# First virtual tile's weighted sum of gathered up-rows moved from the tensor engine to the vector engine, with the plan, the semaphores and the bank handover adjusted

A Trainium2 kernel in raw Bass, reviewed for correctness before it was run.

## The reference

~~~python
import jax, jax.numpy as jnp
from jax import lax
import numpy as np
D_MODEL = 1024
BATCH = 1
SEQ = 512
DEPTH = 1
DEC_BATCH = 1
DEC_SEQ = 32
PAST_LEN = 256
CHUNK = 64
RET_HEADS = 4
RET_HEAD_DIM = 128
RET_WIDTH = RET_HEADS * RET_HEAD_DIM
CONV_WIDTH = D_MODEL - RET_WIDTH
MIX_WIDTH = RET_WIDTH + CONV_WIDTH
IN_WIDTH = 4 * RET_WIDTH + 2 * CONV_WIDTH
CONV_KERNEL = 31
ROPE_BASE = 10000.0
PEER_HEADS = 8
PEER_KEYS = 128
PEER_EXPERTS = PEER_KEYS * PEER_KEYS
PEER_TOPK = 16
PEER_KEY_DIM = 128
PEER_BLOCK = 256
EPS = 1e-6
kernel_name = 'retention_conformer_peer_stream'
def _rmsnorm(x, gain):
    xf = x.astype(jnp.float32)
    y = xf * lax.rsqrt(jnp.mean(xf * xf, axis=-1, keepdims=True) + EPS)
    return (y * gain.astype(jnp.float32)).astype(x.dtype)
def _rotary(t, pos):
    half = t.shape[-1] // 2
    inv_freq = ROPE_BASE ** (-jnp.arange(half, dtype=jnp.float32) / half)
    ang = pos[:, None] * inv_freq[None, :]
    cos, sin = jnp.cos(ang), jnp.sin(ang)
    t1, t2 = t[..., :half], t[..., half:]
    return jnp.concatenate([t1 * cos - t2 * sin, t1 * sin + t2 * cos], axis=-1)
def _retention_decays():
    return jnp.log1p(-jnp.exp2(-5.0 - jnp.arange(RET_HEADS, dtype=jnp.float32)))
def _retention_block(q, k, v, s, log_gamma):
    L = q.shape[2]
    idx = jnp.arange(L, dtype=jnp.float32)
    diff = idx[:, None] - idx[None, :]
    causal = diff >= 0
    decay = jnp.where(causal[None], jnp.exp(log_gamma[:, None, None] * jnp.where(causal, diff, 0.0)[None]), 0.0)
    scores = jnp.einsum('bhld,bhmd->bhlm', q, k) * decay[None]
    cross = jnp.exp(log_gamma[:, None] * (idx[None, :] + 1.0))
    out = (jnp.einsum('bhlm,bhme->bhle', scores, v)
           + jnp.einsum('bhld,bhde->bhle', q, s) * cross[None, :, :, None])
    k_w = k * jnp.exp(log_gamma[:, None] * (L - 1.0 - idx[None, :]))[None, :, :, None]
    s_new = jnp.exp(log_gamma * L)[None, :, None, None] * s + jnp.einsum('bhld,bhle->bhde', k_w, v)
    return out, s_new
def _token_mixers(h, pos, ret_state, conv_buf, w_in, ret_gn_gain, conv_dw, conv_dw_bias,
                  conv_ln_gain, conv_ln_bias, w_out):
    B, L, _ = h.shape
    z = h @ w_in
    q, k, v, g, a, b = jnp.split(
        z, [RET_WIDTH, 2 * RET_WIDTH, 3 * RET_WIDTH, 4 * RET_WIDTH, 4 * RET_WIDTH + CONV_WIDTH], axis=-1)
    def heads(t):
        return t.reshape(B, L, RET_HEADS, RET_HEAD_DIM).transpose(0, 2, 1, 3).astype(jnp.float32)
    q = _rotary(heads(q), pos)
    k = _rotary(heads(k), pos) * (RET_HEAD_DIM ** -0.5)
    v = heads(v)
    blk = min(CHUNK, L)
    n_blk = L // blk
    def to_blocks(t):
        return t.reshape(B, RET_HEADS, n_blk, blk, RET_HEAD_DIM).transpose(2, 0, 1, 3, 4)
    log_gamma = _retention_decays()
    def step(s, qkv):
        o_blk, s = _retention_block(qkv[0], qkv[1], qkv[2], s, log_gamma)
        return s, o_blk
    s_new, o = lax.scan(step, ret_state.astype(jnp.float32), (to_blocks(q), to_blocks(k), to_blocks(v)))
    o = o.transpose(1, 2, 0, 3, 4).reshape(B, RET_HEADS, L, RET_HEAD_DIM)
    oc = o - jnp.mean(o, axis=-1, keepdims=True)
    o = oc * lax.rsqrt(jnp.mean(oc * oc, axis=-1, keepdims=True) + EPS)
    o = o.transpose(0, 2, 1, 3).reshape(B, L, RET_WIDTH) * ret_gn_gain.astype(jnp.float32)
    y_ret = jax.nn.silu(g.astype(jnp.float32)) * o
    u = a * jax.nn.sigmoid(b)
    ext = jnp.concatenate([conv_buf.astype(u.dtype), u], axis=1)
    c = lax.conv_general_dilated(ext, conv_dw[:, None, :].astype(u.dtype), window_strides=(1,),
                                 padding='VALID', dimension_numbers=('NWC', 'WIO', 'NWC'),
                                 feature_group_count=CONV_WIDTH)
    c = c.astype(jnp.float32) + conv_dw_bias.astype(jnp.float32)
    cm = c - jnp.mean(c, axis=-1, keepdims=True)
    c = (cm * lax.rsqrt(jnp.mean(cm * cm, axis=-1, keepdims=True) + EPS)
         * conv_ln_gain.astype(jnp.float32) + conv_ln_bias.astype(jnp.float32))
    y_conv = jax.nn.silu(c)
    y = jnp.concatenate([y_ret, y_conv], axis=-1).astype(h.dtype) @ w_out
    new_buf = ext[:, ext.shape[1] - (CONV_KERNEL - 1):]
    return y, s_new.astype(h.dtype), new_buf
def _peer(x2d, peer_query, peer_sub_keys, peer_down, peer_up):
    T, D = x2d.shape
    n_blocks = -(-T // PEER_BLOCK)
    xp = jnp.pad(x2d, ((0, n_blocks * PEER_BLOCK - T), (0, 0)))
    keys = peer_sub_keys.astype(jnp.float32)
    def block(xb):
        P = xb.shape[0]
        qry = (xb @ peer_query).reshape(P, PEER_HEADS, 2, PEER_KEY_DIM).astype(jnp.float32)
        scores = jnp.einsum('phsd,hsnd->phsn', qry, keys)
        top_s, top_i = lax.top_k(scores, PEER_TOPK)
        cand = top_s[:, :, 0, :, None] + top_s[:, :, 1, None, :]
        best_s, best_c = lax.top_k(cand.reshape(P, PEER_HEADS, PEER_TOPK * PEER_TOPK), PEER_TOPK)
        ia = jnp.take_along_axis(top_i[:, :, 0], best_c // PEER_TOPK, axis=-1)
        ib = jnp.take_along_axis(top_i[:, :, 1], best_c % PEER_TOPK, axis=-1)
        expert = (ia * PEER_KEYS + ib).reshape(P, PEER_HEADS * PEER_TOPK)
        gate = jax.nn.softmax(best_s, axis=-1).reshape(P, PEER_HEADS * PEER_TOPK)
        u_rows = peer_down[expert]
        act = jax.nn.gelu(jnp.einsum('pd,ped->pe', xb, u_rows).astype(jnp.float32))
        v_rows = peer_up[expert]
        return jnp.einsum('pe,ped->pd', (gate * act).astype(xb.dtype), v_rows)
    out = lax.map(block, xp.reshape(n_blocks, PEER_BLOCK, D))
    return out.reshape(n_blocks * PEER_BLOCK, D)[:T]
def _layer(x, pos, ret_state, conv_buf, norm_mix, w_in, ret_gn_gain, conv_dw, conv_dw_bias,
           conv_ln_gain, conv_ln_bias, w_out, norm_ffn, peer_query, peer_sub_keys, peer_down, peer_up):
    y, s_new, buf_new = _token_mixers(_rmsnorm(x, norm_mix), pos, ret_state, conv_buf, w_in, ret_gn_gain,
                                      conv_dw, conv_dw_bias, conv_ln_gain, conv_ln_bias, w_out)
    x = x + y
    h = _rmsnorm(x, norm_ffn)
    x = x + _peer(h.reshape(-1, x.shape[-1]), peer_query, peer_sub_keys, peer_down, peer_up).reshape(x.shape)
    return x, s_new, buf_new
def setup_inputs(seed: int = 0) -> dict:
    key = jax.random.key(seed)
    ks = jax.random.split(key, 20)
    f32 = jnp.float32
    nrm = lambda k, shape, scale: scale * jax.random.normal(k, shape, f32)
    return {
        'x_prompt': nrm(ks[0], (BATCH, SEQ, D_MODEL), 1.0),
        'x_sample': nrm(ks[1], (DEC_BATCH, DEC_SEQ, D_MODEL), 1.0),
        'state_retention': nrm(ks[2], (DEPTH, DEC_BATCH, RET_HEADS, RET_HEAD_DIM, RET_HEAD_DIM), 1.0),
        'state_conv': nrm(ks[3], (DEPTH, DEC_BATCH, CONV_KERNEL - 1, CONV_WIDTH), 0.5),
        'norm_mix': 1.0 + nrm(ks[4], (DEPTH, D_MODEL), 0.02),
        'w_in': nrm(ks[5], (DEPTH, D_MODEL, IN_WIDTH), D_MODEL ** -0.5),
        'ret_gn_gain': 1.0 + nrm(ks[6], (DEPTH, RET_WIDTH), 0.02),
        'conv_dw': nrm(ks[7], (DEPTH, CONV_KERNEL, CONV_WIDTH), CONV_KERNEL ** -0.5),
        'conv_dw_bias': nrm(ks[8], (DEPTH, CONV_WIDTH), 0.02),
        'conv_ln_gain': 1.0 + nrm(ks[9], (DEPTH, CONV_WIDTH), 0.02),
        'conv_ln_bias': nrm(ks[10], (DEPTH, CONV_WIDTH), 0.02),
        'w_out': nrm(ks[11], (DEPTH, MIX_WIDTH, D_MODEL), MIX_WIDTH ** -0.5),
        'norm_ffn': 1.0 + nrm(ks[12], (DEPTH, D_MODEL), 0.02),
        'peer_query': nrm(ks[13], (DEPTH, D_MODEL, PEER_HEADS * 2 * PEER_KEY_DIM), D_MODEL ** -0.5),
        'peer_sub_keys': nrm(ks[14], (DEPTH, PEER_HEADS, 2, PEER_KEYS, PEER_KEY_DIM), PEER_KEY_DIM ** -0.5),
        'peer_down': nrm(ks[15], (DEPTH, PEER_EXPERTS, D_MODEL), D_MODEL ** -0.5),
        'peer_up': nrm(ks[16], (DEPTH, PEER_EXPERTS, D_MODEL), PEER_HEADS ** -0.5),
        'norm_final': 1.0 + nrm(ks[17], (D_MODEL,), 0.02),
    }
def reference(x_prompt, x_sample, state_retention, state_conv, norm_mix, w_in, ret_gn_gain, conv_dw,
              conv_dw_bias, conv_ln_gain, conv_ln_bias, w_out, norm_ffn, peer_query, peer_sub_keys,
              peer_down, peer_up, norm_final):
    bp, lp, _ = x_prompt.shape
    ls = x_sample.shape[1]
    pos_p = jnp.arange(lp, dtype=jnp.float32)
    pos_s = PAST_LEN + jnp.arange(ls, dtype=jnp.float32)
    ret0 = jnp.zeros((bp, RET_HEADS, RET_HEAD_DIM, RET_HEAD_DIM), x_prompt.dtype)
    conv0 = jnp.zeros((bp, CONV_KERNEL - 1, CONV_WIDTH), x_prompt.dtype)
    xp, xs = x_prompt, x_sample
    ret_p, ret_s, conv_p, conv_s = [], [], [], []
    for l in range(DEPTH):
        weights = (norm_mix[l], w_in[l], ret_gn_gain[l], conv_dw[l], conv_dw_bias[l], conv_ln_gain[l],
                   conv_ln_bias[l], w_out[l], norm_ffn[l], peer_query[l], peer_sub_keys[l],
                   peer_down[l], peer_up[l])
        xp, r, c = _layer(xp, pos_p, ret0, conv0, *weights)
        ret_p.append(r)
        conv_p.append(c)
        xs, r, c = _layer(xs, pos_s, state_retention[l], state_conv[l], *weights)
        ret_s.append(r)
        conv_s.append(c)
    y_prompt = _rmsnorm(xp, norm_final)
    y_sample = _rmsnorm(xs, norm_final)
    return (y_prompt, y_sample, jnp.stack(ret_p), jnp.stack(ret_s), jnp.stack(conv_p), jnp.stack(conv_s))
_drawn_inputs = setup_inputs
def setup_inputs(seed=0):
    import zlib
    import numpy as np
    out = dict(_drawn_inputs(seed))
    spreads = {}
    factors = {'ret_gn_gain': 39.269,
     'conv_ln_gain': 35.795,
     'conv_ln_bias': 33.03,
     'norm_final': 24.163,
     'norm_ffn': 17.891}
    for name, (base, spread) in spreads.items():
        noise = np.random.default_rng([zlib.crc32(name.encode()), seed]).standard_normal(out[name].shape)
        drawn = base * np.exp(spread * noise) if base else spread * noise
        out[name] = __import__('jax').numpy.asarray(drawn.astype(out[name].dtype))
    for name, factor in factors.items():
        out[name] = (out[name] * factor).astype(out[name].dtype)
    return out
~~~

## The kernel before

This version passed the check below.

Parts that the change does not touch are left out, as marked.

~~~python
import math
from contextlib import ExitStack
import numpy as np
import concourse.bass as bass
from concourse import mybir
FP32 = mybir.dt.float32
U32 = mybir.dt.uint32
ALU = mybir.AluOpType
ACT = mybir.ActivationFunctionType
AX = mybir.AxisListType
P = 128
D = 1024
KD = D // P
SEQ, DEC = 512, 32
T = SEQ + DEC
TILES = SEQ // P + 1
ROWS = [P] * (SEQ // P) + [DEC]
SAMPLE = TILES - 1
PAST = 256
HEADS, HD = 4, 128
RW = HEADS * HD
CW = D - RW
CT = CW // P
TAPS = 31
PAD = TAPS - 1
SEC = 512
SECTIONS = (4 * RW + 2 * CW + D) // SEC
S_Q, S_K, S_V, S_G, S_A, S_B, S_OUT = 0, 1, 2, 3, 4, 5, 6
WEIGHT_ORDER = [S_A, S_B, S_Q, S_K, S_G, S_V, S_OUT, S_OUT + 1]
WSLOTS = 3
PH, KEYS, TOPK = 8, 128, 16
EXPERTS = KEYS * KEYS
FOLDED = P // DEC
HT = TILES - 1
VT = HT * PH + PH // FOLDED
HEAD_W = KD * 2 * KEYS
EPS = 1e-6
LOWEST = -3.0e38
SLOTS = 11
GATES = 4
GROUP = 4
GROUPS = TOPK // GROUP
DIAGS = 8
BUFS = HT
PROJ = 6
def shape_constants():
# ... lines 47 to 58 left out
    diff = i[None, :] - i[:, None]
    scale = HD ** -0.5
    decay = np.zeros((P, HEADS, P), f)
    cross = np.zeros((P, HEADS, P), f)
    key_decay = np.zeros((P, 2, HEADS), f)
    for h in range(HEADS):
        decay[:, h] = np.where(diff >= 0, np.exp(log_gamma[h] * np.maximum(diff, 0)), 0.0) * scale
        cross[:, h] = np.exp(log_gamma[h] * (i + 1.0))[None, :]
        key_decay[:, 0, h] = np.exp(log_gamma[h] * (P - 1.0 - i)) * scale
        key_decay[:DEC, 1, h] = np.exp(log_gamma[h] * (DEC - 1.0 - i[:DEC])) * scale
    ident = np.eye(P, dtype=f)
    fold = (np.arange(P)[:, None] % DEC == np.arange(P)[None, :]).astype(f)
# ... lines 71 to 74 left out
C_TRIG = 0
C_DECAY = C_TRIG + TILES * HD
C_CROSS = C_DECAY + HEADS * P
C_KDEC = C_CROSS + HEADS * P
C_IDENT = C_KDEC + 2 * HEADS
C_FOLD = C_IDENT + P
C_IOTA = C_FOLD + P
C_WIDTH = C_IOTA + TOPK
G_MIX = 0
G_RET = G_MIX + KD
G_BIAS = G_RET + HEADS
G_LNG = G_BIAS + CT
G_LNB = G_LNG + CT
G_TAPS = G_LNB + CT
G_WIDTH = G_TAPS + CT * TAPS
def gammas(length):
    return [float(np.exp(np.log1p(-np.exp2(-5.0 - h)) * length)) for h in range(HEADS)]
EXT = PAD + SEQ + PAD + DEC
WIDE = EXT - PAD
HALF = T // 2
BLOCKS = ((0, P), (P, T))
def plan():
# ... lines 97 to 99 left out
        return [("ret_qT", t), ("ret_kT", t)]
    def scores(t):
        return [("ret_scores", t)]
    def out(t):
        return [("ret_out", t), ("ret_state", t)]
    def back(t):
        return [("ret_yT", t)]
    def mix(t, i):
        return [("mix_out", t, i)]
    def turn(kind, t):
        return [(kind, t, 0), (kind, t, 1)]
    def query(t):
        return [("query", t)]
    def keys(t):
        return [("scores", t)]
    def sums(vt, g):
        return [("sum", vt, g)]
    def blocks(kind):
        return [(kind, b) for b in range(len(BLOCKS))]
    def glu(s, *parts):
        return [("glu", s, c, i) for c, i in parts]
    late = [(c, i) for c in (2, 3) for i in range(2)]
    order = turn("norm_t", 0) + turn("norm_t", 1) + turn("norm_t", 2) + glu(S_A, (0, 0), (1, 0)) + turn("norm_t", 3)
    order += turn("norm_t", SAMPLE) + glu(S_A, (0, 1), (1, 1)) + glu(S_B, (0, 0), (0, 1), (1, 0), (1, 1))
    order += glu(S_A, *late) + glu(S_B, *late) + rows(S_Q, *range(TILES)) + rows(S_K, *range(TILES)) + rows(S_G, 0)
    order += blocks("ln_mean") + rows(S_G, 1) + blocks("ln_var") + rows(S_G, 2, 3, SAMPLE)
    order += rows(S_V, 0) + head(0) + rows(S_V, 1) + scores(0) + head(1) + out(0) + rows(S_V, 2) + scores(1) + back(0)
    order += mix(0, 0) + out(1) + head(2) + mix(0, 1) + scores(2) + back(1) + rows(S_V, 3) + turn("ffn_t", 0)
    order += query(0) + keys(0) + out(2) + head(3) + rows(S_V, SAMPLE) + scores(3) + mix(1, 0) + back(2) + mix(1, 1)
    order += out(3) + head(4) + scores(4) + turn("ffn_t", 1) + query(1) + keys(1) + back(3) + out(4) + mix(2, 0)
    order += back(4) + mix(2, 1) + sums(0, 0) + mix(3, 0) + turn("ffn_t", 2) + query(2) + mix(3, 1) + sums(0, 1)
    order += keys(2) + mix(4, 0) + turn("ffn_t", 3) + query(3) + sums(0, 2) + mix(4, 1) + keys(3) + sums(0, 3)
    return order + turn("ffn_t", 4) + query(4) + sums(1, 0) + keys(4) + sums(1, 1)
PLAN = plan()
BY = {"norm_t": "dve", "glu": "act", "qkvg": "act", "ln_mean": "dve", "ln_var": "dve", "ret_qT": "act", "ret_kT": "act",
      "ret_scores": "dve", "ret_out": "dve", "ret_state": "dve", "ret_yT": "act", "mix_out": "dve", "ffn_t": "act",
      "query": "act", "scores": "dve"}
JOBS = [name for name in PLAN if name[0] != "sum"]
JOB = {name: n for n, name in enumerate(JOBS)}
EMPTIED = {name: sum(BY[other[0]] == BY[name[0]] for other in JOBS[:n + 1]) for name, n in JOB.items()}
BANKS = 8
SUM_BANKS = 4
Q_BANKS = SUM_BANKS
FIRST_SUM = JOB[("ffn_t", 0, 0)]
BANK = {name: n % BANKS if n < FIRST_SUM else SUM_BANKS + (n - FIRST_SUM) % (BANKS - SUM_BANKS)
        for name, n in JOB.items()}
BEFORE = {name: [other for other in JOBS[:n] if BANK[other] == BANK[name]][-1:] for name, n in JOB.items()}
BEFORE_SUMS = [[name for name in JOBS if BANK[name] == b][-1] for b in range(SUM_BANKS)]
OPENING = [0, 1, 2, 3, 4, 5, 6, 0, 1, 2, 3, 7, 8, 9, 10]
CYCLE = [4, 5, 6, 0, 1, 2, 3, 7, 8, 9, 10]
SLOT = OPENING + [CYCLE[n % SLOTS] for n in range(VT * TOPK - len(OPENING))]
PLACE = [6, 7, 4, 5, 8, 9, 10, 0, 1, 2, 3]
TURN = [SLOT[:n + 1].count(slot) for n, slot in enumerate(SLOT)]
FORMER = [max((m for m in range(max(0, n - SLOTS), n) if SLOT[m] == slot), default=None)
          for n, slot in enumerate(SLOT)]
def build(nc, x_prompt, x_sample, state_ret, conv_state, weights, head_weights, params, consts, gain_ffn, gain_final,
          experts, y_prompt, y_sample, ret_prompt, ret_sample, conv_prompt, conv_sample):
    ctx = ExitStack()
    with ctx:
        def sb(name, shape, dt=FP32):
            return ctx.enter_context(nc.sbuf_tensor(name, shape, dt))
        def sem(name):
            return ctx.enter_context(nc.semaphore(name))
# ... lines 163 to 166 left out
        ring_rows = arena[:, :].rearrange("p (s d) -> p s d", s=SLOTS)
        xs = sb("xs", [P, TILES, D])
        hn = sb("hn", [P, TILES, D])
        scratch = hn[:, 2:TILES, :].rearrange("p t d -> p (t d)")
# ... lines 171 to 225 left out
        codes_f = sb("codes_f", [P, 4, TOPK])
        best_s = sb("best_s", [P, BUFS, TOPK])
        best_i = sb("best_i", [P, TOPK], U32)
        picked = sb("picked", [P, 2, TOPK])
        expert = sb("expert", [P, BUFS, TOPK], U32)
        neg_max = sb("neg_max", [P, BUFS])
        gate = sb("gate", [P, BUFS, TOPK])
        gate_sum = sb("gate_sum", [P, BUFS])
        gate_scale = sb("gate_scale", [P, BUFS])
        dots = sb("dots", [P, 2, TOPK])
        gl = sb("gl", [P, 2, TOPK])
        weight = sb("weight", [P, 2, TOPK])
        ps = ctx.enter_context(nc.psum_tensor("ps", [P, 8, SEC], FP32))
        def bank(name):
            return ps[:, BANK[name], :]
        def rows_of(n):
            return ring_rows[:, PLACE[SLOT[n]]]
        s_x = [sem(f"s_x{t}") for t in range(TILES)]
# ... lines 244 to 295 left out
        def _(sp):
            def x_rows(t):
                rows = x_prompt[t * P:(t + 1) * P, :] if t < SAMPLE else x_sample
                sp.dma_start(xs[0:ROWS[t], t, :], rows).then_inc(s_x[t], 16)
            def weight_rows(s):
                n = WEIGHT_ORDER.index(s)
# ... lines 302 to 350 left out
            for t in range(TILES):
                sp.wait_ge(s_yout, t + 1)
                out = y_prompt[t * P:(t + 1) * P, :] if t < SAMPLE else y_sample
                sp.dma_start(out, xs[0:ROWS[t], t, :]).then_inc(s_out, 16)
            sp.wait_ge(s_out, 16 * TILES)
            sp.wait_ge(s_convout, 32)
            sp.wait_ge(s_retout, 32)
        @block.gpsimd
        def _(pool):
            nc.gpsimd.memset(neg_half[:, :], -0.5)
            pool.drain()
            means = []
            def inverse_root(out, in_, rows, n, ready):
                nc.gpsimd.tensor_scalar(out=out, in0=in_, scalar1=1.0 / n, scalar2=EPS, op0=ALU.mult, op1=ALU.add)\
                    .then_inc(s_mean, 1)
# ... lines 366 to 369 left out
                nc.gpsimd.tensor_tensor(out=out, in0=out, in1=power if width == 1 else power.to_broadcast([rows, width]),
                                        op=ALU.pow).then_inc(ready, 1)
            for t in range(TILES):
                pool.wait_ge(s_sq, t + 1)
# ... lines 374 to 391 left out
            def decayed_keys(t):
# ... lines 393 to 396 left out
                k_rot = z[0:r, t, S_K].rearrange("p (h d) -> p h d", h=HEADS)
                nc.gpsimd.tensor_tensor(out=k_dec[0:r], in0=k_rot, in1=kd, op=ALU.mult).then_inc(s_kdec, 1)
            def retention_root(t):
                pool.wait_ge(s_ostat, t + 1)
# ... lines 401 to 415 left out
            def gathers(vt, lo=0, hi=TOPK):
                for k in range(lo, hi):
                    n = vt * TOPK + k
                    if FORMER[n] is not None:
                        pool.wait_ge(s_used, FORMER[n] + 1)
                    pool.indirect_dma_start(rows_of(n), None, experts,
                                            bass.IndirectOffsetOnAxis(ap=expert[:, vt % BUFS, k:k + 1], axis=0))\
# ... lines 423 to 459 left out
        def _(act):
# ... lines 461 to 479 left out
            def rows_in(s, t):
# ... lines 481 to 483 left out
                if s == S_G:
                    if t >= GATES:
                        act.wait_ge(s_gate, t - GATES + 1)
                    nc.scalar.activation(gate_tanh(t)[0:r], src, ACT.Tanh, scale=0.5)
                    emptied(nc.scalar.activation(z[0:r, t, s], src, ACT.Copy, scale=0.5))
                else:
                    emptied(nc.scalar.activation(z[0:r, t, s], src, ACT.Copy))
            def turned_heads(t):
                r = ROWS[t]
                for kind, dst in (("ret_qT", qT), ("ret_kT", kT)):
                    filled((kind, t))
                    src = bank((kind, t)).rearrange("p (h n) -> p h n", h=HEADS)[:, :, 0:r]
                    emptied(nc.scalar.activation(dst[:, :, 0:r], src, ACT.Copy))
            def turned_back(t):
                r = ROWS[t]
                filled(("ret_yT", t))
                src = bank(("ret_yT", t)).rearrange("p (h n) -> p h n", h=HEADS)
                for h in range(HEADS):
                    last = nc.scalar.activation(yT[:, h, t * P:t * P + r], src[:, h, 0:r], ACT.Copy,
                                                scale=par[:, G_RET + h:G_RET + h + 1])
                emptied(last)
            def squares(b):
# ... lines 506 to 541 left out
            def mixed_squares(t):
# ... lines 543 to 545 left out
                elif t:
                    act.wait_ge(s_pe, JOB[("ret_yT", SAMPLE)] + 1)
                square_sum(xs[0:ROWS[t], t], TILES + t, ROWS[t], hn[0:ROWS[t], t])
            def turned_rows(t):
                r = ROWS[t]
                for i in range(2):
                    name = ("ffn_t", t, i)
                    filled(name)
                    src = bank(name).rearrange("p (k t) -> p k t", k=4)[:, :, 0:r]
                    emptied(nc.scalar.activation(hT[:, 4 * i:4 * i + 4, t * P:t * P + r], src, ACT.Copy))
            def first_query(t):
                r = ROWS[t]
                filled(("query", t))
                src = bank(("query", t))[:, 0:2 * P].rearrange("p (s t) -> p s t", s=2)[:, :, 0:r]
                emptied(nc.scalar.activation(first_queryT[:, t % 2, :, 0:r], src, ACT.Copy))
            def later_query(head, i):
                act.wait_ge(s_proj, (head - 1) * PROJ + (i + 1))
                if i < 2:
                    dst, src = queryT[:, i, 0:SEQ], ps[:, Q_BANKS + i, :]
                else:
                    dst = queryT[:, :, SEQ:T]
                    src = ps[:, Q_BANKS + 2, 0:2 * DEC].rearrange("p (s t) -> p s t", s=2)
                nc.scalar.activation(dst, src, ACT.Copy).then_inc(s_queries, 1)
            def later_scores(head):
                if head >= 2:
                    act.wait_ge(s_best, (head - 1) * HT)
                for s in range(2):
                    act.wait_ge(s_proj, (head - 1) * PROJ + (4 + s))
                    src = ps[:, Q_BANKS + s, :].rearrange("p (t n) -> p t n", t=HT)
                    nc.scalar.activation(scores[head % 2][:, :, s, :], src, ACT.Copy).then_inc(s_scored, 1)
                act.wait_ge(s_proj, head * PROJ)
                dst = sampleT.rearrange("p (s n) -> p s n", s=2)[:, :, head * DEC:(head + 1) * DEC]
                src = ps[:, Q_BANKS + 2, 0:2 * DEC].rearrange("p (s n) -> p s n", s=2)
                nc.scalar.activation(dst, src, ACT.Copy).then_inc(s_scored, 1)
            def turned_scores():
                act.wait_ge(s_best, (PH - 1) * HT)
                act.wait_ge(s_turned, 1)
                src = ps[:, Q_BANKS, :].rearrange("p (s v n) -> p v s n", s=2, v=2)
                nc.scalar.activation(scores[PH % 2][:, 0:2], src, ACT.Copy).then_inc(s_scored, 1)
            def softmax(vt):
                u = vt % BUFS
                act.wait_ge(s_best, vt + 1)
                nc.scalar.activation(neg_max[:, u:u + 1], best_s[:, u, 0:1], ACT.Copy, scale=-1.0)
                act.drain()
                nc.scalar.activation(gate[:, u, :], best_s[:, u, :], ACT.Exp, bias=neg_max[:, u:u + 1],
                                     accum_out=gate_sum[:, u:u + 1]).then_inc(s_exp, 1)
            def normalized(vt):
                u = vt % BUFS
                act.wait_ge(s_scale, vt + 1)
                nc.scalar.activation(gate[:, u, :], gate[:, u, :], ACT.Copy, scale=gate_scale[:, u:u + 1])
            def group(vt, g):
                base = ident if vt < HT * PH else fold
                ks = slice(g * GROUP, (g + 1) * GROUP)
                act.wait_ge(s_dot, vt * GROUPS + g + 1)
                nc.scalar.activation(gl[:, vt % 2, ks], dots[:, vt % 2, ks], ACT.Gelu_apprx_tanh)
                act.drain()
                for k in range(g * GROUP, (g + 1) * GROUP):
                    nc.scalar.activation(weight[:, vt % 2, k:k + 1], gl[:, vt % 2, k:k + 1], ACT.Copy,
                                         scale=gate[:, vt % BUFS, k:k + 1])
                act.drain()
                for k in range(g * GROUP, (g + 1) * GROUP):
                    n = vt * TOPK + k
                    if n >= DIAGS:
                        act.wait_ge(s_used, n - DIAGS + 1)
                    nc.scalar.activation(diag[:, n % DIAGS, :], base, ACT.Copy, scale=weight[:, vt % 2, k:k + 1])\
                        .then_inc(s_diag, 1)
            def head_tile(vt, behind):
                normalized(vt)
                for g in range(GROUPS):
                    group(vt, g)
                    if g == 2 and vt + 1 < VT:
                        softmax(vt + 1)
                    if g in behind:
                        behind[g]()
            mixed_squares(0)
            turned_back(1)
            rows_in(S_V, 3)
            turned_rows(0)
            first_query(0)
            turned_heads(3)
            rows_in(S_V, SAMPLE)
            softmax(0)
            turned_back(2)
            mixed_squares(1)
            turned_heads(4)
            turned_rows(1)
            first_query(1)
            turned_back(3)
            turned_back(4)
# ... lines 635 to 659 left out
            def final_squares(t):
                act.wait_ge(s_acc, (PH - 1) * HT + t + 1)
                square_sum(xs[0:ROWS[t], t], 2 * TILES + t, ROWS[t], hn[0:ROWS[t], t])
            head_tile(VT - 2, {1: lambda: [final_squares(t) for t in range(SAMPLE - 1)],
                               3: lambda: final_squares(SAMPLE - 1)})
            head_tile(VT - 1, {})
            act.wait_ge(s_acc, VT)
            square_sum(xs[0:DEC, SAMPLE], 2 * TILES + SAMPLE, DEC, hn[0:DEC, SAMPLE])
        @block.vector
        def _(dve):
# ... lines 670 to 677 left out
            def normed(t):
                r = ROWS[t]
                dve.wait_ge(s_rstd, t + 1)
                v.tensor_scalar(out=hn[0:r, t], in0=xs[0:r, t], scalar1=rstd[0:r, t:t + 1], scalar2=None,
                                op0=ALU.mult).then_inc(s_hn, 1)
            def turned(t):
                r = ROWS[t]
                for i in range(2):
# ... lines 686 to 689 left out
                    emptied(v.tensor_tensor(out=hT[:, 4 * i:4 * i + 4, t * P:t * P + r], in0=src, in1=gain,
                                            op=ALU.mult))
            normed(0)
            normed(1)
            dve.wait_ge(s_par, 16)
            v.tensor_scalar(out=half_ln[:, :], in0=par[:, G_LNG:G_TAPS], scalar1=0.5, scalar2=None, op0=ALU.mult)
            turned(0)
            normed(2)
# ... lines 698 to 703 left out
            def glu(c):
                dve.wait_ge(s_by["act"], EMPTIED[("glu", S_B, c, 1)])
                return v.scalar_tensor_tensor(out=u[:, c, PAD:EXT], in0=conv[:, c, :], scalar=1.0, in1=u[:, c, PAD:EXT],
                                              op0=ALU.add, op1=ALU.mult)
            def tap(c, j):
                gain = par[:, G_TAPS + c * TAPS + j:G_TAPS + c * TAPS + j + 1]
                if j == 0:
                    return v.tensor_scalar(out=conv[:, c, :], in0=u[:, c, 0:WIDE], scalar1=gain,
                                           scalar2=par[:, G_BIAS + c:G_BIAS + c + 1], op0=ALU.mult, op1=ALU.add)
                return v.scalar_tensor_tensor(out=conv[:, c, :], in0=u[:, c, j:j + WIDE], scalar=gain,
                                              in1=conv[:, c, :], op0=ALU.mult, op1=ALU.add)
            def gated(t):
                r = ROWS[t]
                dve.wait_ge(s_by["act"], EMPTIED[("qkvg", S_G, t)])
                v.scalar_tensor_tensor(out=z[0:r, t, S_G], in0=gate_tanh(t)[0:r], scalar=1.0, in1=z[0:r, t, S_G],
                                       op0=ALU.add, op1=ALU.mult).then_inc(s_gate, 1)
            def mean_off(b):
                name = ("ln_mean", b)
# ... lines 722 to 761 left out
            def conv_silu(b):
                lo, hi = BLOCKS[b]
                dve.wait_ge(s_yt, b + 1)
                v.scalar_tensor_tensor(out=yT[:, HEADS:KD, lo:hi], in0=conv[:, :, lo:hi], scalar=1.0,
                                       in1=yT[:, HEADS:KD, lo:hi], op0=ALU.add, op1=ALU.mult).then_inc(s_yconv, 1)
            def four(name, n):
                return bank(name).rearrange("p (h n) -> p h n", h=HEADS)[:, :, 0:n]
# ... lines 769 to 807 left out
            def mix_add(t, i):
                name = ("mix_out", t, i)
                filled(name)
                part = xs[0:ROWS[t], t, i * SEC:(i + 1) * SEC]
                emptied(v.tensor_tensor(out=part, in0=bank(name)[0:ROWS[t]], in1=part, op=ALU.add))
            dve.wait_ge(s_st, 32)
            dve.drain()
# ... lines 815 to 851 left out
            def peer_norm(t):
                r = ROWS[t]
                dve.wait_ge(s_rstd, TILES + t + 1)
                gain = row_gain if t else first_gain
                v.scalar_tensor_tensor(out=hn[0:r, t], in0=xs[0:r, t], scalar=rstd[0:r, TILES + t:TILES + t + 1],
                                       in1=gain[0:r, :], op0=ALU.mult, op1=ALU.mult).then_inc(s_hn, 1)
            def first_scores(t):
                name = ("scores", t)
# ... lines 860 to 884 left out
            def top_second(vt):
                top16(scored(vt, 1), sc_cut[:, 1, :], top_s[:, 1, :], top_i[:, vt % 2, 1, :])
                dve.drain()
                v.tensor_tensor(out=cand[:, :].rearrange("p (a b) -> p a b", a=TOPK),
                                in0=top_s[:, 0, :].unsqueeze(2).to_broadcast([P, TOPK, TOPK]),
                                in1=top_s[:, 1, :].unsqueeze(1).to_broadcast([P, TOPK, TOPK]), op=ALU.add)
                dve.drain()
            def top_sums(vt):
                top16(cand[:, :], cand_cut[:, :], best_s[:, vt % BUFS, :], best_i[:, :])
                dve.drain()
                v.tensor_scalar(out=pair_i[:, vt % 2, 0, :], in0=best_i[:, :], scalar1=4, scalar2=None,
                                op0=ALU.logical_shift_right)
                v.tensor_scalar(out=pair_i[:, vt % 2, 1, :], in0=best_i[:, :], scalar1=TOPK - 1, scalar2=None,
                                op0=ALU.bitwise_and).then_inc(s_best, 1)
                dve.drain()
                v.tensor_copy(codes_f[:, :, :], codes[:, vt % 2])
                dve.drain()
                at = codes_f[:, 2:4, :].rearrange("p s k -> p (s k)").unsqueeze(2)
                apart = picks.rearrange("p s a b -> p (s a) b")
                v.tensor_tensor(out=apart, in0=at.to_broadcast([P, 2 * TOPK, TOPK]),
                                in1=iota.unsqueeze(1).to_broadcast([P, 2 * TOPK, TOPK]), op=ALU.is_equal)
                dve.drain()
                v.tensor_tensor(out=picks, in0=picks,
                                in1=codes_f[:, 0:2, :].unsqueeze(2).to_broadcast([P, 2, TOPK, TOPK]), op=ALU.mult)
                dve.drain()
                v.tensor_reduce(out=picked[:, :, :], in_=picks, axis=AX.X, op=ALU.add)
                dve.drain()
                v.scalar_tensor_tensor(out=expert[:, vt % BUFS, :], in0=picked[:, 0, :], scalar=float(KEYS),
                                       in1=picked[:, 1, :], op0=ALU.mult, op1=ALU.add).then_inc(s_idx, 1)
            def gate_scales(vt):
                u = vt % BUFS
                dve.wait_ge(s_exp, vt + 1)
                v.reciprocal(gate_scale[:, u:u + 1], gate_sum[:, u:u + 1]).then_inc(s_scale, 1)
            def tile_of(vt):
                return vt % HT if vt < PH * HT else SAMPLE
            def weigh(vt, g):
                for k in range(g * GROUP, (g + 1) * GROUP):
                    n = vt * TOPK + k
                    dve.wait_ge(s_slot[SLOT[n]], slot_filled(n))
                    last = v.tensor_tensor_reduce(out=rows_of(n)[:, 0:D], in0=rows_of(n)[:, 0:D],
                                                  in1=hn[:, tile_of(vt)], scale=1.0, scalar=0.0, op0=ALU.mult,
                                                  op1=ALU.add, accum_out=dots[:, vt % 2, k:k + 1])
                last.then_inc(s_dot, 1)
            def add(vt):
                tile = tile_of(vt)
                rows = ROWS[tile]
                dve.wait_ge(s_used, (vt + 1) * TOPK)
                total = ps[0:rows, 2 * (vt % 2):2 * (vt % 2) + 2, :].rearrange("p b n -> p (b n)")
                v.tensor_tensor(out=xs[0:rows, tile], in0=total, in1=xs[0:rows, tile], op=ALU.add).then_inc(s_acc, 1)
            dve.wait_ge(s_gain1, 16)
            peer_norm(0)
            dve.wait_ge(s_rot, TILES)
            dve.drain()
            first_scores(0)
            top_first(0)
            top_second(0)
            top_sums(0)
            ret_out(2)
            ret_state(2)
            ret_scores(3)
            mix_add(1, 0)
            mix_add(1, 1)
            ret_out(3)
            ret_state(3)
            ret_scores(4)
            dve.wait_ge(s_gain, 16)
            peer_norm(1)
            first_scores(1)
            top_first(1)
            ret_out(4)
            ret_state(4)
            top_second(1)
            mix_add(2, 0)
            top_sums(1)
            mix_add(2, 1)
            gate_scales(0)
            weigh(0, 0)
            mix_add(3, 0)
            peer_norm(2)
            mix_add(3, 1)
            weigh(0, 1)
            first_scores(2)
            top_first(2)
            mix_add(4, 0)
            peer_norm(3)
            weigh(0, 2)
            top_second(2)
            mix_add(4, 1)
            top_sums(2)
            weigh(0, 3)
            peer_norm(4)
            first_scores(3)
            gate_scales(1)
            weigh(1, 0)
            top_first(3)
            weigh(1, 1)
            add(0)
            top_second(3)
            weigh(1, 2)
            top_sums(3)
            first_scores(4)
            weigh(1, 3)
            gate_scales(2)
            weigh(2, 0)
            add(1)
            weigh(2, 1)
            top_first(4)
            weigh(2, 2)
            top_second(4)
            weigh(2, 3)
            top_sums(4)
            for vt in range(3, VT - 2):
                gate_scales(vt)
                weigh(vt, 0)
                top_first(vt + 2)
                weigh(vt, 1)
                add(vt - 1)
                top_second(vt + 2)
                weigh(vt, 2)
                top_sums(vt + 2)
                weigh(vt, 3)
            def final_norm(t):
                r = ROWS[t]
                dve.wait_ge(s_rstd, 2 * TILES + t + 1)
                v.scalar_tensor_tensor(out=xs[0:r, t], in0=xs[0:r, t], scalar=rstd[0:r, 2 * TILES + t:2 * TILES + t + 1],
                                       in1=row_gain[0:r, :], op0=ALU.mult, op1=ALU.mult).then_inc(s_yout, 1)
            gate_scales(VT - 2)
            dve.wait_ge(s_rep, 16 * (FOLDED - 1))
            for g in range(GROUPS):
                weigh(VT - 2, g)
                if g == 1:
                    add(VT - 3)
            gate_scales(VT - 1)
            weigh(VT - 1, 0)
            add(VT - 2)
            weigh(VT - 1, 1)
            weigh(VT - 1, 2)
            weigh(VT - 1, 3)
            dve.wait_ge(s_gain2, 16)
            for t in range(SAMPLE):
                final_norm(t)
            add(VT - 1)
            final_norm(SAMPLE)
        @block.tensor
        def _(pe):
            mm = nc.tensor.matmul
            def open_bank(name):
                for before in BEFORE[name]:
                    pe.wait_ge(s_by[BY[before[0]]], EMPTIED[before])
                return bank(name)
            def done(ins):
# ... lines 1036 to 1061 left out
            def channel_sums(kind, b):
                lo, hi = BLOCKS[b]
                if kind == "ln_mean" and hi > SEQ:
                    hi = WIDE
                out = open_bank((kind, b))
# ... lines 1067 to 1108 left out
            def mix_out(t, i):
# ... lines 1110 to 1112 left out
                rows_times(("mix_out", t, i), yT, section(S_OUT + i), ROWS[t], t * P)
            def sample_scores(out, queries, keys):
                for s in range(2):
                    last = mm(out[:, s * DEC:(s + 1) * DEC], keys[:, s, :], queries[:, s, SEQ:T], start=True, stop=True)
                return last
            def first_query(t):
                r = ROWS[t]
                pe.wait_ge(s_by["act"], EMPTIED[("ffn_t", t, 1)])
                out = open_bank(("query", t))
                for s in range(2):
                    for k in range(KD):
# ... lines 1124 to 1126 left out
            def first_scores(t):
                pe.wait_ge(s_by["act"], EMPTIED[("query", t)])
                out = open_bank(("scores", t))
                keys, n = head_w[0][1], ROWS[t]
                for s in range(2):
                    queries = first_queryT[:, t % 2, s, 0:n]
                    if t == SAMPLE:
                        last = mm(out[:, s * DEC:(s + 1) * DEC], keys[:, s, :], queries, start=True, stop=True)
                    else:
                        last = mm(out[:, s * KEYS:(s + 1) * KEYS], queries, keys[:, s, :], start=True, stop=True)
                done(last)
            def later_query(head, i):
                weights = head_w[head % 2][0]
                if head == 1:
                    pe.wait_ge(s_by["act"], EMPTIED[("query", SAMPLE)])
                    pe.wait_ge(s_by["dve"], EMPTIED[("scores", SAMPLE)])
                else:
                    pe.wait_ge(s_scored, (head - 2) * 3 + (i + 1))
                pe.wait_ge(s_hw[head % 2], 16 * (head // 2 + 1))
                out = ps[:, Q_BANKS + i, :]
                if i < 2:
                    for k in range(KD):
                        last = mm(out, weights[:, k, i * KEYS:(i + 1) * KEYS], hT[:, k, 0:SEQ], start=k == 0,
                                  stop=k == KD - 1)
                else:
                    for s in range(2):
                        for k in range(KD):
                            last = mm(out[:, s * DEC:(s + 1) * DEC], weights[:, k, s * KEYS:(s + 1) * KEYS],
                                      hT[:, k, SEQ:T], start=k == 0, stop=k == KD - 1)
                last.then_inc(s_proj, 1)
            def later_scores(head):
                keys = head_w[head % 2][1]
                for i in range(3):
                    pe.wait_ge(s_queries, (head - 1) * 3 + (i + 1 if i < 2 else 3))
                    out = ps[:, Q_BANKS + i, :]
                    if i < 2:
                        for t in range(HT):
                            last = mm(out[:, t * KEYS:(t + 1) * KEYS], queryT[:, i, t * P:(t + 1) * P], keys[:, i, :],
                                      start=True, stop=True)
                    else:
                        last = sample_scores(out, queryT, keys)
                    last.then_inc(s_proj, 1)
            def sum_up(vt, g):
                if g == 0 and vt >= 2:
                    pe.wait_ge(s_acc, vt - 1)
                elif g == 0:
                    for before in BEFORE_SUMS[2 * vt:2 * vt + 2]:
                        pe.wait_ge(s_by[BY[before[0]]], EMPTIED[before])
                for k in range(g * GROUP, (g + 1) * GROUP):
                    n = vt * TOPK + k
                    pe.wait_ge(s_diag, n + 1)
                    for half in range(2):
                        last = mm(ps[:, 2 * (vt % 2) + half, :], diag[:, n % DIAGS, :],
                                  rows_of(n)[:, D + half * SEC:D + (half + 1) * SEC], start=k == 0, stop=k == TOPK - 1)
                    last.then_inc(s_used, 1)
            def head_tile(vt, behind):
                for g in range(GROUPS):
                    sum_up(vt, g)
                    if g in behind:
                        behind[g]()
            def next_head(head, m):
                if m == 0:
                    return {0: lambda: later_query(head + 1, 0), 2: lambda: later_query(head + 1, 1)}
                if m == 1:
                    return {0: lambda: later_query(head + 1, 2), 2: lambda: later_scores(head + 1)}
                return {}
            for step in PLAN:
                if step[0] == "norm_t":
                    pe.wait_ge(s_hn, step[1] + 1)
                    row_transposes(*step)
                elif step[0] == "glu":
                    if step[1:] == (S_A, 0, 0):
                        pe.wait_ge(s_by["dve"], EMPTIED[("norm_t", 2, 1)])
                    elif step[1:] == (S_A, 0, 1):
                        pe.wait_ge(s_by["dve"], EMPTIED[("norm_t", SAMPLE, 1)])
                    glu_part(*step[1:])
                elif step[0] == "qkvg":
# ... lines 1204 to 1214 left out
                elif step[0] == "mix_out":
                    mix_out(*step[1:])
                elif step[0] == "ffn_t":
                    pe.wait_ge(s_hn, TILES + step[1] + 1)
                    row_transposes(*step)
                elif step[0] == "query":
                    if step[1] == 0:
                        pe.wait_ge(s_hw[0], 16)
# ... lines 1223 to 1245 left out
_INS = ["x_prompt", "x_sample", "state_ret", "conv_state", "weights", "head_weights", "params", "consts", "gain_ffn",
        "gain_final", "experts"]
_OUTS = [("y_prompt", (SEQ, D)), ("y_sample", (DEC, D)), ("ret_prompt", (P, HEADS, HD)), ("ret_sample", (P, HEADS, HD)),
         ("conv_prompt", (P, CT, PAD)), ("conv_sample", (P, CT, PAD))]
def lay_out(inputs):
# ... lines 1251 to 1253 left out
    queries = a["peer_query"][0].reshape(KD, P, PH, 2 * KEYS).transpose(2, 1, 0, 3).reshape(PH, P, HEAD_W)
    keys = a["peer_sub_keys"][0].transpose(0, 3, 1, 2).reshape(PH, P, 2 * KEYS)
    def columns(x):
        return x.reshape(-1, P).T
# ... lines 1258 to 1260 left out
    out = {
# ... lines 1262 to 1264 left out
        "weights": weights,
        "head_weights": np.concatenate([queries, keys], axis=2),
        "params": params, "consts": shape_constants(),
        "gain_ffn": a["norm_ffn"], "gain_final": a["norm_final"][None, :],
# ... lines 1269 to 1271 left out
def program(nc, arrays):
    args = [nc.dram_tensor(n, arrays[n].shape, FP32, kind="ExternalInput").ap() for n in _INS]
    args += [nc.dram_tensor(n, shape, FP32, kind="ExternalOutput").ap() for n, shape in _OUTS]
# ... lines 1275 to 1286 left out
~~~

## The change

For the first of the virtual tiles, the sixteen gathered up-rows are no longer summed by diagonal matmuls into PSUM. ScalarE publishes each weight on `s_diag`, and VectorE adds weight times row straight into `xs[:, 0]` with `scalar_tensor_tensor`, one group at a time between its other work. This takes `sums(0, g)` out of the tensor engine's plan while the mixer's last matmuls run, and it saves the sixteen diagonals and `add(0)`. From the second tile on the matmul path is kept, and it starts after `s_acc` reports the first tile complete.

~~~diff
--- before.py
+++ after.py
@@ -126,10 +126,10 @@
     order += rows(S_V, 0) + head(0) + rows(S_V, 1) + scores(0) + head(1) + out(0) + rows(S_V, 2) + scores(1) + back(0)
     order += mix(0, 0) + out(1) + head(2) + mix(0, 1) + scores(2) + back(1) + rows(S_V, 3) + turn("ffn_t", 0)
     order += query(0) + keys(0) + out(2) + head(3) + rows(S_V, SAMPLE) + scores(3) + mix(1, 0) + back(2) + mix(1, 1)
     order += out(3) + head(4) + scores(4) + turn("ffn_t", 1) + query(1) + keys(1) + back(3) + out(4) + mix(2, 0)
-    order += back(4) + mix(2, 1) + sums(0, 0) + mix(3, 0) + turn("ffn_t", 2) + query(2) + mix(3, 1) + sums(0, 1)
-    order += keys(2) + mix(4, 0) + turn("ffn_t", 3) + query(3) + sums(0, 2) + mix(4, 1) + keys(3) + sums(0, 3)
+    order += back(4) + mix(2, 1) + mix(3, 0) + turn("ffn_t", 2) + query(2) + mix(3, 1)
+    order += keys(2) + mix(4, 0) + turn("ffn_t", 3) + query(3) + mix(4, 1) + keys(3)
     return order + turn("ffn_t", 4) + query(4) + sums(1, 0) + keys(4) + sums(1, 1)
 PLAN = plan()
 BY = {"norm_t": "dve", "glu": "act", "qkvg": "act", "ln_mean": "dve", "ln_var": "dve", "ret_qT": "act", "ret_kT": "act",
       "ret_scores": "dve", "ret_out": "dve", "ret_state": "dve", "ret_yT": "act", "mix_out": "dve", "ffn_t": "act",
@@ -599,10 +599,14 @@
                 act.wait_ge(s_dot, vt * GROUPS + g + 1)
                 nc.scalar.activation(gl[:, vt % 2, ks], dots[:, vt % 2, ks], ACT.Gelu_apprx_tanh)
                 act.drain()
                 for k in range(g * GROUP, (g + 1) * GROUP):
-                    nc.scalar.activation(weight[:, vt % 2, k:k + 1], gl[:, vt % 2, k:k + 1], ACT.Copy,
-                                         scale=gate[:, vt % BUFS, k:k + 1])
+                    ready = nc.scalar.activation(weight[:, vt % 2, k:k + 1], gl[:, vt % 2, k:k + 1], ACT.Copy,
+                                                 scale=gate[:, vt % BUFS, k:k + 1])
+                    if vt == 0:
+                        ready.then_inc(s_diag, 1)
+                if vt == 0:
+                    return
                 act.drain()
                 for k in range(g * GROUP, (g + 1) * GROUP):
                     n = vt * TOPK + k
                     if n >= DIAGS:
@@ -924,8 +928,16 @@
                     last = v.tensor_tensor_reduce(out=rows_of(n)[:, 0:D], in0=rows_of(n)[:, 0:D],
                                                   in1=hn[:, tile_of(vt)], scale=1.0, scalar=0.0, op0=ALU.mult,
                                                   op1=ALU.add, accum_out=dots[:, vt % 2, k:k + 1])
                 last.then_inc(s_dot, 1)
+            def sum_here(g):
+                for k in range(g * GROUP, (g + 1) * GROUP):
+                    dve.wait_ge(s_diag, k + 1)
+                    v.scalar_tensor_tensor(out=xs[:, 0], in0=rows_of(k)[:, D:2 * D], scalar=weight[:, 0, k:k + 1],
+                                           in1=xs[:, 0], op0=ALU.mult, op1=ALU.add).then_inc(s_used, 1)
+                    dve.drain()
+                if g == GROUPS - 1:
+                    dve.drain().then_inc(s_acc, 1)
             def add(vt):
                 tile = tile_of(vt)
                 rows = ROWS[tile]
                 dve.wait_ge(s_used, (vt + 1) * TOPK)
@@ -962,24 +974,27 @@
             mix_add(3, 0)
             peer_norm(2)
             mix_add(3, 1)
             weigh(0, 1)
+            sum_here(0)
             first_scores(2)
             top_first(2)
             mix_add(4, 0)
             peer_norm(3)
             weigh(0, 2)
+            sum_here(1)
             top_second(2)
             mix_add(4, 1)
             top_sums(2)
             weigh(0, 3)
+            sum_here(2)
             peer_norm(4)
             first_scores(3)
             gate_scales(1)
             weigh(1, 0)
+            sum_here(3)
             top_first(3)
             weigh(1, 1)
-            add(0)
             top_second(3)
             weigh(1, 2)
             top_sums(3)
             first_scores(4)
@@ -1166,12 +1181,13 @@
                     else:
                         last = sample_scores(out, queryT, keys)
                     last.then_inc(s_proj, 1)
             def sum_up(vt, g):
-                if g == 0 and vt >= 2:
+                if g == 0 and vt >= 3:
                     pe.wait_ge(s_acc, vt - 1)
                 elif g == 0:
-                    for before in BEFORE_SUMS[2 * vt:2 * vt + 2]:
+                    pe.wait_ge(s_acc, 1)
+                    for before in BEFORE_SUMS[2 * (vt % 2):2 * (vt % 2) + 2]:
                         pe.wait_ge(s_by[BY[before[0]]], EMPTIED[before])
                 for k in range(g * GROUP, (g + 1) * GROUP):
                     n = vt * TOPK + k
                     pe.wait_ge(s_diag, n + 1)
~~~

## The check

The check is the build for the chip, then a run in the instruction-level simulator with its race detector on. The run must end, and the outputs must be finite and agree with the reference within bounds. The ways it can end:

A. it passes
B. a data race: two accesses to the same memory (SBUF, PSUM or DRAM) that nothing orders, a PSUM bank conflict among them
C. a semaphore race: a wait that different increments can meet, or an increment or clear that is not ordered with a wait and can change what the wait sees
D. deadlock or hang: instructions wait on each other for ever, whether the build finds the cycle, the simulator stops, or the run times out
E. NaN or inf turns up in an output or on the way
F. wrong values: finite, but they differ from the reference by more than the check allows
G. a read of memory that was never written or still holds another tile's data, or an access out of bounds
H. the build refuses the kernel: no space, an operand or instruction that the hardware rules do not allow, or a check of the builder such as low-precision accumulation
I. the chip stops the program with an error

## The review, before the run

**Ring slots and `s_used` (the riskiest place).** A gather into a used slot waits for that slot's previous row to be summed: `pool.wait_ge(s_used, FORMER[n] + 1)`. For tile 0 the increments of `s_used` used to come from the tensor engine, independently of VectorE's order. They now come only from `sum_here`, on VectorE itself, so VectorE's program order decides whether gathers can proceed.

`OPENING` is `[0, 1, 2, 3, 4, 5, 6, 0, 1, 2, 3, 7, 8, 9, 10]`. Only seven slots are used before slot 0 comes round again, so `SLOT[7] = 0`, `FORMER[7] = 0` and `TURN[7] = 2`. The gather of n = 7 therefore needs `s_used >= 1`. Working through the groups in VectorE's order:

- `weigh(0, 0)` reads n = 0..3. All are first uses, so none waits.
- `weigh(0, 1)` reads n = 4..7. Rows 4, 5 and 6 are first uses, but row 7 needs `s_used >= 1`. At this point VectorE has run no `sum_here`, because `sum_here(0)` is the next line. `s_used` is 0.
- `weigh(0, 2)` reads n = 8..11 and needs `s_used >= 4`. `sum_here(0)` would have given 4.
- `weigh(0, 3)` reads n = 12..15. Row 15 needs 5, and `sum_here(1)` would have given 8.
- `weigh(1, 0)` reads n = 16..19 with formers 5..8, so it needs 9. `sum_here(2)` would have given 12.

Only `weigh(0, 1)` fails, and it closes a cycle. VectorE sits at `dve.wait_ge(s_slot[SLOT[n]], slot_filled(n))` for the second fill of slot 0. GpSimd sits at `s_used >= 1` before issuing that gather. The increment belongs to `sum_here(0)`, behind VectorE's wait.

No other engine can supply it. The tensor engine's first `s_used` increment is in `sum_up(1, 0)`, which now waits for `pe.wait_ge(s_acc, 1)`, raised only by `sum_here(3)`. ScalarE waits in `group(0, 1)` for the second `s_dot`. The body of `slot_filled` is not shown, but it must require the second fill, or row 7 would be read as row 0. In the earlier version `sums(0, 0)` on the tensor engine released slot 0 while VectorE waited, so the same wait was harmless.

**Two producers of `s_used`.** VectorE gives 1..16 and the tensor engine gives the rest. The tensor engine starts after `s_acc >= 1`, raised by a drain behind all sixteen VectorE increments, so the two never mix. Safe.

**`s_diag`.** ScalarE alone increments it: 16 weights, then diagonals. `dve.wait_ge(s_diag, k + 1)` and `pe.wait_ge(s_diag, n + 1)` still count correctly.

**`weight[:, 0]`.** ScalarE rewrites it at tile 2, after `s_dot >= 9` from `weigh(2, 0)`, which follows `sum_here(3)` and its drains. Safe.

**`diag`.** It is first written at n = 16, after `s_used >= 9`. No earlier matmul reads it.

**`xs[:, 0]`.** `mix_add`, `peer_norm(0)` and `sum_here` are all on VectorE, and each addition is followed by `dve.drain()`. ScalarE's `mixed_squares(0)` precedes `peer_norm(0)` through `s_rstd`. Safe.

**Row halves.** `weigh` overwrites `[:, 0:D]` and `sum_here` reads `[:, D:2 * D]`. They are disjoint, and the fill was awaited earlier on the same engine.

**PSUM banks.** Tile 1 takes banks 2 and 3, and tile 2 takes banks 0 and 1, each after its own `BEFORE_SUMS` entries. Tile 3 waits for `s_acc >= 2`, which is `add(1)`. Jobs exclude sums, so `BANK` is unchanged. Safe.

**`s_acc` totals.** `sum_here(3)` replaces `add(0)` with one increment, so later thresholds hold.

**Shapes and numerics.** All operands are `[P, 1024]` fp32 in SBUF with a `[P, 1]` scalar. The fp32 sum differs only in rounding order.

The place that deserves the least trust is `weigh(0, 1)` placed before `sum_here(0)`.

Chances: A 2%, B 1%, C 1%, D 94%, E 0.5%, F 0.5%, G 0.5%, H 0.5%, I 0%.

Forecast: D

## The result

The version deadlocked.

~~~text
DeadlockException: Deadlock detected!
simulate(): machine quiescent with 9 timeline(s) still parked — deadlock:
  core 0 I-11287: parked on DeviceAcquire { device: Engine { engine: DVE, component: WAIT_STAGE }, role: OTHER, parts: DeviceParts { mask: 65535, mode: 0 } }
  core 0 I-266: parked on SemWait { wait: SyncWait { sync_type: semaphore, id: 163, ant_name: Some("s_used"), wait_mode: sem_ge_imm, wait_value: Some(1), wait_reg: None }, receive_overhead_ns: 8 }
  core 0 I-2670: parked on SemWait { wait: SyncWait { sync_type: semaphore, id: 162, ant_name: Some("s_dot"), wait_mode: sem_ge_imm, wait_value: Some(2), wait_reg: None }, receive_overhead_ns: 8 }
  core 0 I-2671: parked on DeviceAcquire { device: Engine { engine: Activation, component: WAIT_STAGE }, role: OTHER, parts: DeviceParts { mask: 65535, mode: 0 } }
  core 0 I-5663: parked on SemWait { wait: SyncWait { sync_type: semaphore, id: 151, ant_name: Some("s_slot0"), wait_mode: sem_ge_imm, wait_value: Some(32), wait_reg: None }, receive_overhead_ns: 7 }
  core 0 I-5665: parked on DeviceAcquire { device: Engine { engine: DVE, component: WAIT_STAGE }, role: OTHER, parts: DeviceParts { mask: 65535, mode: 0 } }
  core 0 I-5666: parked on DeviceAcquire { device: Engine { engine: DVE, component: WAIT_STAGE }, role: OTHER, parts: DeviceParts { mask: 65535, mode: 0 } }
  core 0 I-89: parked on SemWait { wait: SyncWait { sync_type: semaphore, id: 116, ant_name: Some("s_pe"), wait_mode: sem_ge_imm, wait_value: Some(105), wait_reg: None }, receive_overhead_ns: 0 }
  core 0 I-9130: parked on SemWait { wait: SyncWait { sync_type: semaphore, id: 123, ant_name: Some("s_hn"), wait_mode: sem_ge_imm, wait_value: Some(9), wait_reg: None }, receive_overhead_ns: 12 }
  Core 0: PL waits for PE, PE waits for DVE, DVE waits for PL.
  Core 0: PL is stuck at I-266 (RegisterMove, just before kernel.py:421): s_used (Sem163) is 0 and must be >= 1. PE I-9208 (Matmult, kernel.py:1195) would add 1, but comes 69 instructions after I-9130, where PE is stuck; 543 more instructions would add to it.
  Core 0: PE is stuck at I-9130 (EventSemaphore, just before kernel.py:1060): s_hn (Sem123) is 8 and must be >= 9. DVE I-5690 (TensorScalarPtr, kernel.py:860) would add 1, but comes 21 instructions after I-5663, where DVE is stuck; 1 more instruction would add to it.
  Core 0: DVE is stuck at I-5663 (CustomDveAnt, kernel.py:928): s_slot0 (Sem151) is 16 and must be >= 32. PL I-267 (DMACopy, kernel.py:421) would add 16, but comes 1 instruction after I-266, where PL is stuck; 48 more instructions would add to it.
[cut]
~~~

## The repair

A later version passed the same check. Against the failing version:

~~~diff
--- before.py
+++ after.py
@@ -968,20 +968,20 @@
             top_second(1)
             mix_add(2, 0)
             top_sums(1)
             mix_add(2, 1)
             gate_scales(0)
             weigh(0, 0)
             mix_add(3, 0)
             peer_norm(2)
             mix_add(3, 1)
+            sum_here(0)
             weigh(0, 1)
-            sum_here(0)
             first_scores(2)
             top_first(2)
             mix_add(4, 0)
             peer_norm(3)
             weigh(0, 2)
             sum_here(1)
             top_second(2)
             mix_add(4, 1)
             top_sums(2)
~~~

## Why

**The fault.** It lies in the order of VectorE's calls, once that engine became the producer of the semaphore that frees ring slots.

In the failing version the calls on VectorE run in this order: `weigh(0, 0)`, then the `mix_add(3, …)` and `peer_norm(2)` work, then `weigh(0, 1)`, then `sum_here(0)`. `weigh(0, 1)` is the waiter. `sum_here(0)`, which holds the release, comes after it on the same in-order engine.

`weigh(0, 1)` covers rows 4 to 7. `OPENING` begins `[0, 1, 2, 3, 4, 5, 6, 0, …]`, so row 7 goes into slot 0, already taken by row 0. Hence `FORMER[7]` is 0, and GpSimd executes `pool.wait_ge(s_used, FORMER[n] + 1)` with value 1 before that gather. The first increment of `s_used` is now in `sum_here(0)`.

**How the message follows.** Each stuck value matches the count.

- GpSimd: "s_used (Sem163) is 0 and must be >= 1". Only row 7 has a former row 0.
- VectorE: "s_slot0 (Sem151) is 16 and must be >= 32". This is the second fill of slot 0, again row 7, at `dve.wait_ge(s_slot[SLOT[n]], slot_filled(n))`. The gather I-267 is one instruction behind GpSimd's wait.
- ScalarE: `s_dot` must be at least 2. `group(0, 1)` waits for the end of `weigh(0, 1)`.
- TensorE: "s_hn (Sem123) is 8 and must be >= 9". From `pe.wait_ge(s_hn, TILES + step[1] + 1)` with `TILES` = 5, this is the `ffn_t` step of tile 3. It needs `peer_norm(3)`, which is also behind `weigh(0, 1)`.

The tool draws the ring through TensorE, because it names a matmul in `sum_up` as the instruction that would add to `s_used`. The shorter ring needs only two engines: VectorE waits for the gather, and the gather waits for `sum_here(0)` on VectorE. The sixteen increments of `sum_here` are among the "543 more instructions": 34 virtual tiles of 16 rows give 544 increments in all.

In the version before, `sums(0, 0)` stood in TensorE's plan right after `mix(2, 1)`. TensorE raised `s_used` there, ahead of the `mix(3, 0)` that VectorE's `mix_add(3, 0)` awaits before `weigh(0, 1)`, so the same wait was harmless.

**The repair.** It moves one line: `sum_here(0)` now precedes `weigh(0, 1)`. Nothing it needs lies behind `weigh(0, 1)`. `s_diag` 1 to 4 come from `group(0, 0)`, whose VectorE inputs are `gate_scales(0)` and `weigh(0, 0)`, both earlier, and in the failing run ScalarE had gone past it to the `s_dot` wait of `group(0, 1)`. `s_used` then reaches 4, and row 7 needs 1.

The other placements were already sound. `weigh(0, 2)` needs 4, `weigh(0, 3)` needs 5 and has 8, `weigh(1, 0)` needs 9 and has 12, and `weigh(1, 1)` needs 13 and has 16. The repair removes the cycle itself and the check passes, so it is a cure.

The new condition `vt >= 3`, the `BEFORE_SUMS` index, ScalarE's early return and the dropped `add(0)` are untouched by the repair and have no part in the hang.

**Not settled.** The engine of I-89, waiting on `s_pe` for 105, is not named, and the report is cut. Nothing shows it to be more than a follower.

## On a chip

The chip would very probably hang too, since both waits are real semaphore waits in the kernel's instruction streams and no engine can supply the missing increment. This rests on the code and on the Trainium skill's page "Debugging Trainium Hangs", which lists unsatisfiable semaphore waits among the usual causes of kernel hangs; the execution would end in a timeout. It was not run on a chip.

## The review in hindsight

The review was right in letter and in cause. The step that decided it was "VectorE's program order decides whether gathers can proceed", followed by working out `SLOT` and `FORMER` group by group. That count singled out row 7 as the only unmet need, and the tool's values of 0 against 1 and 16 against 32 are the ones it gives. It also inferred the second fill from the hidden `slot_filled`, which the value 32 confirms.

One detail is inexact: in the earlier version TensorE raised `s_used` before `mix(3, 0)`, so before VectorE could pass `mix_add(3, 0)` and reach `weigh(0, 1)`, and not "while VectorE waited" for row 7. Another step was right but could have gone further. To rule out TensorE the review said its first increment, in `sum_up(1, 0)`, "now waits for `pe.wait_ge(s_acc, 1)`". That wait is real, but the run shows TensorE stopped earlier, at `s_hn` for the `ffn_t` step of tile 3. The plan order and the place of `peer_norm(3)` after `weigh(0, 1)` would have shown this. The conclusion does not change, because both waits lie behind the same VectorE instruction.

## What to carry to other kernels

When work that frees a buffer moves from one engine to another, list every wait on the freeing semaphore and find where the new producer stands in its engine's program. If that engine itself waits for a refill of the buffer, the release must come earlier in its order than the first use of the refill. Count this for each group from the actual slot table: here an opening that reused slot 0 at row 7, before all eleven slots had been used, made one placement out of four fail.
